# A change to a kernel

A Trainium2 kernel in raw Bass. Each change is traced through the code before it is run; then its result is given, and at the end why.

## The inputs

From the reference program:

~~~python
D_MODEL = 1024
BATCH = 1
SEQ = 256
DEPTH = 2
CHUNK = 64
N_BRANCH = 3
POOL_GROUPS = 4
POOL_GW = 128
POOL_W = POOL_GROUPS * POOL_GW
POOL_WINDOWS = (2, 4, 8, 16)
ML_HEADS = 4
ML_DH = 128
ML_W = ML_HEADS * ML_DH
CONV_W = 4
FOX_HEADS = 8
FOX_DH = 64
FOX_W = FOX_HEADS * FOX_DH
Q_BLOCK = 128
D_FF = 2816
N_EXPERTS = 8
TOP_K = 2
D_FF_EXPERT = 3584
MOE_BLOCK = 128
NORM_EPS = 1e-6
IN_SIZES = (POOL_W, ML_W, ML_W, ML_W, ML_W, ML_HEADS, ML_HEADS, FOX_W, FOX_W, FOX_W, FOX_HEADS, N_BRANCH * D_MODEL)
IN_W = sum(IN_SIZES)
N_DENSE = (DEPTH + 1) // 2
N_MOE = DEPTH // 2
DEPTH_2 = 1
HEAD_DIM = 64
RWKV_HEADS = 6
RWKV_W = RWKV_HEADS * HEAD_DIM
D_DECAY_LORA = 64
D_AAA_LORA = 64
D_GATE_LORA = 128
RWKV_SPLITS = (RWKV_W, RWKV_W, RWKV_W, D_DECAY_LORA, D_AAA_LORA, D_GATE_LORA)
RWKV_COLS = sum(RWKV_SPLITS)
GN_EPS = 64e-5
NSA_Q_HEADS = 6
NSA_KV_GROUPS = 2
NSA_Q_PER_KV = NSA_Q_HEADS // NSA_KV_GROUPS
NSA_W = NSA_Q_HEADS * HEAD_DIM
NSA_N_BRANCH = 3
CMP_LEN = 32
def setup_inputs(seed=0):
    out = dict(first_inputs(seed))
    for name, value in second_inputs(seed + 1).items():
        if name != "x":
            out[name + "_2"] = value
    return out
def setup_inputs(seed=0):
    import zlib
    import numpy as np
    out = dict(_drawn_inputs(seed))
    spreads = {}
    factors = {'ml_b_i': 64.0,
     'post_mix_norm_2': 3.577,
     'pre_ffn_norm_2': 3.566,
     'post_ffn_norm_2': 18.462,
     'rw_k_k_2': 27.071,
     'rw_k_a_2': 4.239,
     'rw_gn_w_2': 4.492,
     'rw_gn_b_2': 5.612,
     'cmp_pe_k_2': 64.0,
     'cmp_pe_v_2': 8.0,
     's5_lam_re_2': 64.0,
     's5_lam_im_2': 26.096,
     's5_log_dt_2': 27.136,
     's5_b_re_2': 37.088,
     's5_b_im_2': 36.808,
     's5_c_re_2': 35.6,
     's5_c_im_2': 36.2,
     'conv_b_2': 3.63,
     'ple_norm_2': 35.787}
    for name, (base, spread) in spreads.items():
        noise = np.random.default_rng([zlib.crc32(name.encode()), seed]).standard_normal(out[name].shape)
        drawn = base * np.exp(spread * noise) if base else spread * noise
        out[name] = __import__('jax').numpy.asarray(drawn.astype(out[name].dtype))
    for name, factor in factors.items():
        out[name] = (out[name] * factor).astype(out[name].dtype)
    return out
~~~

## The kernel

This version passes the check below. Parts that the changes do not touch are left out, as marked.

~~~python
from contextlib import ExitStack
import numpy as np
import concourse.bass as bass
from concourse import mybir
F32 = mybir.dt.float32
I32 = mybir.dt.int32
ALU = mybir.AluOpType
ACT = mybir.ActivationFunctionType
AX = mybir.AxisListType
P = 128
T = 256
TT = T // P
D = 1024
KD = D // P
SLOTS = 7
# ... lines 16 to 32 left out
N_CMP, CMP_LEN, CMP_STRIDE = 15, 32, 16
# ... lines 34 to 36 left out
class Signal:
    def __init__(self, sem):
        self.sem, self.n = sem, 0
    def on(self, ins, by=1):
        ins.then_inc(self.sem, by)
        self.n += by
        return ins
# ... lines 44 to 46 left out
    def step(self, ins, signal=None):
        s = signal or self.own
        s.on(ins)
        self.e.wait_ge(s.sem, s.n)
    def wait(self, signal, n):
        self.e.wait_ge(signal.sem, n)
class Machine:
    def __init__(self, nc, a, ctx):
        self.nc, self.a, self.ctx = nc, a, ctx
        self.names = {}
        self.slots = SLOTS - 1
        sem = lambda name: ctx.enter_context(nc.semaphore(name))
        self.slab_in = [sem(f"slab_in{i}") for i in range(SLOTS)]
        self.slabs_used = sem("slabs_used")
        self.load_in = [sem(f"load_in{i}") for i in range(6)]
# ... lines 62 to 70 left out
        self.ring = self.sb("ring", [P, SLOTS, SLAB])
        self.bank = [ctx.enter_context(nc.psum_tensor(f"bank{i}", [P, 512], F32)) for i in range(8)]
    def sb(self, name, shape, dt=F32, ctx=None):
        self.made = self.names.get(name, 0)
        self.names[name] = self.made + 1
        name = f"{name}_{self.made}" if self.made else name
        return (ctx or self.ctx).enter_context(self.nc.sbuf_tensor(name, shape, dt))
    def signals(self, n):
        got = self.pools[self.turn][self.taken:self.taken + n]
        self.taken += n
        assert len(got) == n, "more semaphores than a pool has"
        return [Signal(s) for s in got]
    def sem(self):
        return self.signals(1)[0].sem
# ... lines 85 to 90 left out
    def add_slab(self, key, src, kt, n):
        self.number[key] = len(self.plan)
        self.plan.append((src, kt, n))
    def slab_view(self, i):
        _, kt, n = self.plan[i]
        return self.ring[:, i % self.slots, 0:kt * n].rearrange("p (k n) -> p k n", k=kt)
# ... lines 97 to 112 left out
    def mm(self, pe, out, lhsT, rhs, start, stop, signal=None, **kw):
        ins = pe.matmul(out, lhsT, rhs, start=start, stop=stop, **kw)
        if signal is not None:
            signal.on(ins)
# ... lines 117 to 121 left out
    def settle(self, pe, signal):
        pe.wait_ge(signal.sem, signal.n)
        if self.owed:
            pe.sem_inc(self.slabs_used, self.owed)
# ... lines 126 to 129 left out
def plan_slabs(m):
    a = m.a
    for l in range(2):
# ... lines 133 to 136 left out
        for h in range(2):
            for b in range(3):
                m.add_slab((l, "gate", b, h), rows(w, C_GATE + b * D + h * 512, 512), KD, 512)
        for h in range(2):
            for b, name in enumerate(("w_br_pool", "w_br_ml", "w_br_fox")):
# ... lines 142 to 144 left out
        if l == 0:
            for s in range(0, D_FF, 512):
# ... lines 147 to 149 left out
                m.add_slab(("ffd", s), a["ff_w_down"][0][s:s + n, :].rearrange("(k p) n -> p k n", p=P), n // P, D)
def plan_second(m):
# ... lines 152 to 158 left out
    for s in range(0, D_FF, 512):
# ... lines 160 to 162 left out
        m.add_slab(("2d", s), a["w_down_2"][0][s:s + n, :].rearrange("(k p) n -> p k n", p=P), n // P, D)
    m.add_slab(("2", "ple"), a["w_ple_2"][0].rearrange("(k p) n -> p k n", p=P), 2, D)
    for h in range(2):
        m.add_slab(("2", "pgate", h), rows(a["w_ple_gate_2"][0], h * 512, 512), KD, 512)
PARAM_ROWS = [
    [("mix_norm_g", 0, 8), ("pool_scale", 0, 4), ("ml_conv_w", 0, 32), ("ml_norm_g", 0, 4), ("ffn_norm_g", 0, 8),
     ("mix_norm_g", 1, 8), ("pool_scale", 1, 4), ("ml_conv_w", 1, 32), ("ml_norm_g", 1, 4), ("ffn_norm_g", 1, 8),
# ... lines 170 to 183 left out
def param_source(a, name, at, n):
    if name in ("conv_w_2", "conv_b_2"):
        v = flat(a[name])
        return v[at * P:(at + n) * P].rearrange("(r p) -> r p", p=P)
    v = flat(a[name]) if at is None else flat(a[name][at])
    return v.rearrange("(r p) -> r p", p=P)
def setup(m):
    nc, a = m.nc, m.a
    m.xT = m.sb("xT", [P, KD, T])
    m.hT = m.sb("hT", [P, KD, T])
    m.ident = m.sb("ident", [P, P])
    m.ones = m.sb("ones", [P, P])
    m.pair_ones = m.sb("pair_ones", [P, P])
    m.dist = m.sb("dist", [P, 384])
    m.cmask = m.sb("cmask", [P, 384])
    m.kmask = m.sb("kmask", [P, 384])
    m.onehot = m.sb("onehot", [8, 8, P])
    m.invcnt = m.sb("invcnt", [P, 16])
    m.eps = m.sb("eps", [P, 2])
    m.rowmod = m.sb("rowmod", [P, 16])
    m.param = m.sb("param", [P, 4, P])
# ... lines 205 to 216 stand in the diff
            for name, at, n in table:
                m.at[(name, at or 0)] = (t, r)
                r += n
            n_tab.append(r)
# ... lines 221 to 253 stand in the diff
                k.step(g.memset(m.cmask[:], 0.0))
                k.step(g.memset(m.kmask[:], 0.0))
                k.step(g.memset(m.eps[:, 0:1], EPS))
                k.step(g.memset(m.eps[:, 1:2], GN_EPS))
                k.step(g.memset(m.rowmod[:], 1.0))
                k.step(g.memset(m.onehot[:], 0.0))
                k.step(g.iota(iota_i[:], pattern=[[1, 16]], base=1, channel_multiplier=0))
                k.step(g.iota(m.dist[:, 0:128], pattern=[[-1, 128]], base=0, channel_multiplier=1,
# ... lines 262 to 269 stand in the diff
                                base=-64, pattern=[[1, P]], channel_multiplier=0))
                for x in (m.dist, m.cmask):
                    for c in (0, 256):
                        k.step(g.affine_select(out=x[:, c:c + P], in_=x[:, c:c + P], compare_op=ALU.is_ge, fill=BIG,
                                        base=0, pattern=[[-1, P]], channel_multiplier=1))
                for c in (0, 256):
                    k.step(g.affine_select(out=m.kmask[:, c:c + P], in_=m.kmask[:, c:c + P], compare_op=ALU.is_ge, fill=-BIG,
                                    base=0, pattern=[[1, P]], channel_multiplier=-1))
                k.step(g.affine_select(out=m.onehot[:], in_=m.onehot[:], compare_op=ALU.not_equal, fill=1.0, base=0,
                                pattern=[[-1, 8], [0, P]], channel_multiplier=1))
                k.step(g.affine_select(out=m.rowmod[:, 0:8], in_=m.rowmod[:, 0:8], compare_op=ALU.is_ge, fill=0.0, base=0,
                                       pattern=[[-16, 8]], channel_multiplier=1))
                k.step(g.affine_select(out=m.rowmod[:, 0:8], in_=m.rowmod[:, 0:8], compare_op=ALU.is_ge, fill=0.0, base=15,
                                       pattern=[[16, 8]], channel_multiplier=-1), consts)
# ... lines 284 to 318 stand in the diff
        rstd = m.sb("norm_rstd", [P, T], ctx=ctx)
        sq_ready, sum_ready, root_ready, vchain = m.signals(4)
        with nc.Block() as block:
            @block.scalar
            def _(act):
                act.activation(sq[:], src, ACT.Square).then_inc(sq_ready.sem, 1)
                act.wait_ge(sum_ready.sem, 1)
                act.activation(rstd[:], m.bank[7][:, 0:T], ACT.Sqrt, scale=1.0 / width, bias=m.eps[:, 0:1]).then_inc(root_ready.sem, 1)
            @block.tensor
            def _(pe):
                pe.wait_ge(sq_ready.sem, 1)
                for k in range(tiles):
                    m.mm(pe, m.bank[7][:, 0:T], m.ones[:], sq[:, k, :], k == 0, k == tiles - 1,
                         sum_ready if k == tiles - 1 else None)
            @block.vector
            def _(v):
                k_ = Engine(v, vchain.sem)
                v.wait_ge(root_ready.sem, 1)
                k_.step(v.reciprocal(rstd[:], rstd[:]))
                for k in range(tiles):
                    to = dst[:, k, :] if add_to is None else sq[:, k, :]
                    ins = v.scalar_tensor_tensor(out=to, in0=src[:, k, :], scalar=par(m, name, l, k), in1=rstd[:],
                                                 op0=ALU.mult, op1=ALU.mult)
# ... lines 342 to 347 stand in the diff
        m.end_block()
def projections(m, jobs, evacuate, vector_extra=None, extra=None):
    nc = m.nc
    pair_ready, pair_out = m.signals(2)
    pairs = []
    for j, (key, rhs, kt, outs) in enumerate(jobs):
        for q in range(0, len(outs), 2):
            pairs.append((j, q, key, rhs, kt, outs[q:q + 2], q + 2 >= len(outs)))
    with nc.Block() as block:
        @block.tensor
        def _(pe):
            for i, (j, q, key, rhs, kt, outs, last) in enumerate(pairs):
# ... lines 360 to 362 left out
                for h, (c, n) in enumerate(outs):
# ... lines 364 to 371 left out
        def _(v):
            for i, (j, q, key, rhs, kt, outs, last) in enumerate(pairs):
                v.wait_ge(pair_ready.sem, i + 1)
                for h, (c, n) in enumerate(outs):
                    ins = evacuate(v, j, q + h, m.bank[i % 4][0:n, h * T:(h + 1) * T])
                pair_out.on(ins)
        @block.sync
        def _(sp):
            m.prefetch(sp)
        if extra:
            extra(block)
    m.end_block()
def token_major(m, jobs):
    nc = m.nc
    ready, out = m.signals(2)
    with nc.Block() as block:
        @block.tensor
        def _(pe):
            i = 0
            for key, dst, c0, n in jobs:
                w = m.slab(pe, key)
                for t in range(TT):
                    if i >= 4:
                        pe.wait_ge(out.sem, i - 3)
                    for k in range(KD):
                        m.mm(pe, m.bank[i % 4][:, 0:n], m.hT[:, k, t * P:(t + 1) * P], w[:, k, c0:c0 + n], k == 0,
# ... lines 398 to 402 left out
        def _(v):
            i = 0
            for key, dst, c0, n in jobs:
                for t in range(TT):
                    v.wait_ge(ready.sem, i + 1)
                    out.on(v.tensor_copy(dst[:, t, :], m.bank[i % 4][:, 0:n]))
                    i += 1
        @block.sync
        def _(sp):
            m.prefetch(sp)
# ... lines 413 to 415 left out
class GateLogits:
# ... lines 417 to 419 left out
    def start(self, places, per_move=1):
        self.places, self.per_move = places, per_move
        self.made0, self.moved0 = self.made, self.moved
        self.ready, self.out = self.m.signals(2)
    def make(self, pe):
# ... lines 425 to 427 left out
        bank, c = self.places[i % len(self.places)]
        before = i // self.per_move * self.per_move + self.per_move - len(self.places)
        if before > 0 and i % self.per_move == 0:
            pe.wait_ge(self.out.sem, before)
        for k in range(KD):
            m.mm(pe, m.bank[bank][:, c:c + T], w[:, k, t * P:(t + 1) * P], m.hT[:, k, :], k == 0, k == KD - 1,
# ... lines 434 to 437 left out
    def move(self, act):
        n, i = self.per_move, self.moved - self.moved0
        act.wait_ge(self.ready.sem, i + n)
        bank, c = self.places[i % len(self.places)]
        part, at = divmod(self.moved, 8)
        act.activation(self.logits[part][:, at:at + n, :],
                       self.m.bank[bank][:, c:c + n * T].rearrange("p (c n) -> p c n", c=n), ACT.Copy).then_inc(self.out.sem, n)
        self.moved += n
def mixing(m, l):
    nc, a = m.nc, m.a
    rmsnorm(m, m.xT[:], m.hT, "mix_norm_g", l)
    with ExitStack() as ctx:
        sb = lambda name, shape: m.sb(f"{name}_{l}", shape, ctx=ctx)
# ... lines 451 to 459 left out
        with ExitStack() as c2:
            raw = m.sb(f"qk_raw_{l}", [P, 8, CONV_W - 1 + T], ctx=c2)
            wsm = m.sb(f"w_small_{l}", [P, KD, 16], ctx=c2)
            wgrp = m.sb(f"w_grp_{l}", [P, 4, P], ctx=c2)
            dT = m.sb(f"pool_d_{l}", [P, 4, T], ctx=c2)
            cs = m.sb(f"pool_cs_{l}", [P, 4, T], ctx=c2)
            def small_loads(block):
                @block.scalar
                def _(act):
                    w = a["w_in"][l]
                    act.dma_start(wsm[:, :, 0:8], rows(w, C_MLI, 8)).then_inc(m.load_in[2], 16)
# ... lines 471 to 476 stand in the diff
                if j < 3:
                    return v.tensor_copy(raw[:, (j - 1) * 4 + n, CONV_W - 1:], ps)
            projections(m, [((l, "pool"), m.hT, KD, tiles_of(4)), ((l, "mlq"), m.hT, KD, tiles_of(4)),
                            ((l, "mlk"), m.hT, KD, tiles_of(4))], put, extra=small_loads)
            token_major(m, [((l, "mlv"), mv, 0, 512)])
            def put(v, j, n, ps):
                if j == 1:
                    return v.tensor_scalar(fq[:, n, :], ps, FOX_DH ** -0.5, None, ALU.mult)
                if j < 3:
                    return v.tensor_copy((mo, fq, fk)[j][:, n, :], ps)
                to, b = ((gi, m.small[0:4, l:l + 1]), (gf, m.small[0:4, 2 + l:3 + l]), (ff, m.small[0:8, 4 + l:5 + l]))[j - 3]
                return v.tensor_scalar(to[:], ps, b, None, ALU.add)
            projections(m, [((l, "mlo"), m.hT, KD, tiles_of(4)), ((l, "fxq"), m.hT, KD, tiles_of(4)),
                            ((l, "fxk"), m.hT, KD, tiles_of(4)), (wsm, m.hT, KD, [(0, 4)]), (wsm, m.hT, KD, [(4, 4)]),
                            (wsm, m.hT, KD, [(8, 8)])], put)
# ... lines 492 to 504 left out
        projections(m, [((l, "out", h), merged, KD, tiles_of(4)) for h in range(2)],
                    lambda v, j, n, ps: v.tensor_tensor(m.xT[:, 4 * j + n, :], m.xT[:, 4 * j + n, :], ps, ALU.add))
def local_mixers(m, l, u, cs, dT, wgrp, y_pool, raw, acc, qk, mo, gi, gf, ff, gates):
    nc = m.nc
    with ExitStack() as ctx:
# ... lines 510 to 512 left out
        vchain, achain, d_ready, pool_ready, conv_ready, exp_ready, ln_ready, one_in, plus_ready = m.signals(9)
        gates.start([(6, 0), (7, 0)])
        with nc.Block() as block:
            @block.gpsimd
            def _(g):
                g.memset(one[:], 1.0).then_inc(one_in.sem, 1)
            @block.vector
            def _(v):
                k = Engine(v, vchain.sem)
                v.memset(raw[:, :, 0:CONV_W - 1], 0.0)
                for g, w in enumerate(POOL_WINDOWS):
                    k.step(v.tensor_tensor_scan(cs[:, g, :], u[:, g, :], u[:, g, :], 0.0, ALU.add, ALU.bypass))
                for g, w in enumerate(POOL_WINDOWS):
                    k.step(v.tensor_tensor(dT[:, g, w:], cs[:, g, w:], cs[:, g, 0:T - w], ALU.subtract))
                for g, w in enumerate(POOL_WINDOWS):
# ... lines 528 to 530 left out
                for g, w in enumerate(POOL_WINDOWS):
                    ins = v.tensor_tensor(dT[:, g, 0:w], dT[:, g, 0:w], u[:, g, 0:w], ALU.subtract)
                k.step(ins, d_ready)
                for tap in range(CONV_W):
                    for t in range(8):
                        w = par(m, "ml_conv_w", l, tap * 8 + t)
                        src = raw[:, t, tap:tap + T]
                        if tap == 0:
                            ins = v.tensor_scalar(acc[:, t, :], src, w, None, ALU.mult)
                        else:
                            ins = v.scalar_tensor_tensor(out=acc[:, t, :], in0=src, scalar=w, in1=acc[:, t, :],
# ... lines 542 to 550 left out
                plus_ready.on(ins)
# ... lines 552 to 580 left out
            def _(pe):
                for _ in range(2):
                    gates.make(pe)
                pe.wait_ge(d_ready.sem, 1)
                for g in range(4):
                    m.mm(pe, m.bank[g // 2][:, (g % 2) * T:(g % 2 + 1) * T], wgrp[:, g, :], dT[:, g, :], True, True,
                         pool_ready if g == 3 else None)
                for _ in range(6):
                    gates.make(pe)
            @block.sync
            def _(sp):
                m.prefetch(sp)
        m.end_block()
def mlstm(m, l, ctx, qk, mv, mo, gi, gf, y_ml, gates):
    nc = m.nc
    sb = lambda name, shape: m.sb(f"{name}_{l}", shape, ctx=ctx)
# ... lines 597 to 605 left out
    vchain, achain, stats, gt_ready, gt_out, bc_ready, e_ready, w_ready, qk_ready, p_ready, nd_ready, h_ready, sq_ready, \
        ms_ready, rs_ready, floor_ready, den_ready, head_out = m.signals(18)
# ... lines 608 to 691 left out
        def _(sp):
            m.prefetch(sp)
    m.end_block()
def attention(m, name, ctx, heads, put, gates=None, extra=None):
# ... lines 696 to 705 left out
    with nc.Block() as block:
        @block.tensor
        def _(pe):
# ... lines 709 to 722 left out
            for i in range(n):
# ... lines 724 to 733 left out
                pe.transpose(m.bank[2 + b][:, T:384], X[:, b, T:384], m.ident[:]).then_inc(pt_ready.sem, 1)
# ... lines 735 to 770 left out
        if extra:
            extra(block)
# ... lines 773 to 788 left out
        def _(sp):
            m.prefetch(sp)
    m.end_block()
def merge(m, l, ctx, ys, gates, merged):
    nc = m.nc
    tmp = m.sb(f"gated_{l}", [P, 2, T], ctx=ctx)
    br_ready, sig_ready, br_out, vchain = m.signals(4)
    order = [(hf, b, t) for hf in range(2) for b in range(3) for t in range(4)]
    with nc.Block() as block:
        @block.tensor
        def _(pe):
            for i, (hf, b, t) in enumerate(order):
# ... lines 801 to 810 left out
        def _(act):
            for g in range(len(order) // 4):
                part = gates[g // 2][:, g % 2 * 4:g % 2 * 4 + 4, :]
                act.activation(part, part, ACT.Sigmoid).then_inc(sig_ready.sem, 1)
        @block.vector
        def _(v):
            k = Engine(v, vchain.sem)
            for i, (hf, b, t) in enumerate(order):
# ... lines 819 to 825 left out
                else:
                    k.step(v.tensor_tensor(tmp[:, i % 2, :], gates[i // 8][:, i % 8, :], ps, ALU.mult), br_out)
                    k.step(v.tensor_tensor(to, to, tmp[:, i % 2, :], ALU.add))
        @block.sync
        def _(sp):
            m.prefetch(sp)
    m.end_block()
def gated_ffn(m, name, pname, l, keys, act_tile, act_tile_v, tail, extra_bufs):
    nc = m.nc
    nf = D_FF // P
    pair_ready, sig_ready, act_ready, down_done, y_ready, vchain, achain = m.signals(7)
    with ExitStack() as ctx:
# ... lines 838 to 840 left out
        sg = dict(conv=m.signals(1)[0], pair=pair_ready, sig=sig_ready, act=act_ready, down=down_done)
        with nc.Block() as block:
            @block.tensor
            def _(pe):
# ... lines 845 to 854 left out
                for f in range(nf):
                    if f >= 4:
                        pe.wait_ge(act_ready.sem, f - 3)
                    for h in range(2):
                        w = slab(h, f)
                        for k in range(KD):
                            m.mm(pe, m.bank[f % 4][:, h * T:(h + 1) * T], w[:, k, (f % 4) * P:(f % 4 + 1) * P],
                                 m.hT[:, k, :], k == 0, k == KD - 1, pair_ready if h and k == KD - 1 else None)
# ... lines 863 to 869 left out
            def _(act_e):
                k = Engine(act_e, achain.sem)
                for f in range(nf):
                    act_tile(act_e, k, f, m.bank[f % 4], gate[:, f % 2, :], bufs, sg)
# ... lines 874 to 876 left out
                for f in range(nf):
                    if f >= 4:
                        v.wait_ge(down_done.sem, f - 3)
                    act_tile_v(v, k, f, m.bank[f % 4], gate[:, f % 2, :], act[:, f % 4, :], bufs, sg)
                v.wait_ge(down_done.sem, nf)
                for q in range(4):
                    tail(v, q, m.bank[4 + q][:].rearrange("p (c n) -> p c n", c=2))
            @block.sync
            def _(sp):
# ... lines 886 to 892 stand in the diff
            act.wait_ge(sg["act"].sem, f - 1)
        act.activation(gate, bank[:, 0:T], ACT.Silu).then_inc(sg["sig"].sem, 1)
    def times_up(v, k, f, bank, gate, act, bufs, sg):
        v.wait_ge(sg["sig"].sem, f + 1)
        v.tensor_tensor(act, gate, bank[:, T:2 * T], ALU.mult).then_inc(sg["act"].sem, 1)
    def tail(v, q, ps):
        v.tensor_tensor(m.xT[:, 2 * q:2 * q + 2, :], m.xT[:, 2 * q:2 * q + 2, :], ps, ALU.add)
    gated_ffn(m, "ffn", None, 0, ("ffg", "ffu", "ffd"), silu, times_up, tail, [])
def conv_ffn(m):
    rmsnorm(m, m.xT[:], m.hT, "pre_ffn_norm_2")
# ... lines 903 to 913 left out
        for h, to in ((0, bufs[0][:, f % 2, :]), (1, bufs[1][:, 0, :])):
# ... lines 915 to 923 left out
    def tail(v, q, ps):
        v.tensor_copy(m.hT[:, 2 * q:2 * q + 2, :], ps)
    gated_ffn(m, "cffn", None, 0, ("2g", "2u", "2d"), gelu, conv, tail, [("cgate", [P, 2, T]), ("cup", [P, 1, T])])
    rmsnorm(m, m.hT[:], None, "post_ffn_norm_2", add_to=m.xT)
# ... lines 928 to 933 left out
def plan_experts(m):
    a = m.a
    for e in range(N_EXPERTS):
        for w, (b0, nb) in enumerate(WAVES):
            for key, name in (("eg", "moe_w_gate"), ("eu", "moe_w_up")):
                for q in range(KD // 2):
                    src = a[name][0, e, q * 2 * P:(q + 1) * 2 * P, b0 * P:(b0 + nb) * P]
                    m.add_slab((key, e, w, q), src.rearrange("(k p) n -> p k n", p=P), 2, nb * P)
        for w, (b0, nb) in enumerate(WAVES):
            for q in range(nb // 4):
                f = (b0 + 4 * q) * P
                m.add_slab(("ed", e, w, q), a["moe_w_down"][0, e, f:f + 4 * P, :].rearrange("(k p) n -> p k n", p=P), 4, D)
class Experts:
    def __init__(self, m, ctx):
        self.m = m
        sb = lambda name, shape, dt=F32: m.sb(f"moe_{name}", shape, dt, ctx=ctx)
        spare = m.ring[:, SLOTS - 1, :]
        self.h_tok = spare[:, 0:TT * D].rearrange("p (t n) -> p t n", t=TT)
        self.wd, self.yx = spare[:, 2 * D:3 * D], spare[:, 3 * D:4 * D]
# ... lines 953 to 966 left out
        self.actT = [sb(f"actT{w}", [P, GRP, nb, 32]) for w, (b0, nb) in enumerate(WAVES)]
# ... lines 968 to 973 left out
def moe(m):
    rmsnorm(m, m.xT[:], m.hT, "ffn_norm_g", 1)
# ... lines 976 to 980 left out
def route(m, x):
    nc, a = m.nc, m.a
    with ExitStack() as ctx:
        sb = lambda name, shape, dt=F32: m.sb(f"route_{name}", shape, dt, ctx=ctx)
# ... lines 985 to 989 left out
        vchain, gchain, consts, lg_ready, mask_ready, pos_ready, e_ready, top_ready, hturn = m.signals(9)
        with nc.Block() as block:
            @block.sync
            def _(sp):
                sp.dma_start(wr[:], a["moe_w_router"][0].rearrange("(k p) e -> p k e", p=P)).then_inc(m.load_in[3], 16)
                m.prefetch(sp)
            @block.gpsimd
            def _(g_):
                k = Engine(g_, gchain.sem)
                k.step(g_.memset(tri[:], 1.0))
                k.step(g_.affine_select(out=tri[:], in_=tri[:], compare_op=ALU.is_gt, fill=0.0, base=0,
                                        pattern=[[1, P]], channel_multiplier=-1))
                k.step(g_.iota(x.iota[:], pattern=[[1, P]], base=0, channel_multiplier=0,
                               allow_small_or_imprecise_dtypes=True), consts)
                k.step(g_.iota(x.slot[:], pattern=[[32, GRP]], base=0, channel_multiplier=1,
# ... lines 1005 to 1007 left out
                k.step(g_.iota(x.slotx[:, 0:2 * N_EXPERTS], pattern=[[0, N_EXPERTS], [P, 2]], base=CAP, channel_multiplier=1,
                               allow_small_or_imprecise_dtypes=True))
                k.step(g_.memset(x.slotx[:, N_CO - 1:N_CO], -5.0))
                for i, (pattern, base) in enumerate((([[1, 2 * N_EXPERTS]], 1), ([[1, 2 * N_EXPERTS]], 0),
                                                     ([[1, N_EXPERTS], [0, 2]], 0))):
                    k.step(g_.iota(x.ids[:, i, :], pattern=pattern, base=base, channel_multiplier=0,
# ... lines 1014 to 1016 left out
                k.step(g_.iota(x.stepf[:, 2 * N_STEPS + 1:3 * N_STEPS], pattern=[[0, N_EXTRA], [1, D_FFE // P]], base=0,
                               channel_multiplier=0, allow_small_or_imprecise_dtypes=True))
            @block.tensor
            def _(pe):
                pe.wait_ge(m.load_in[3], 16)
                for t in range(TT):
                    for k in range(KD):
                        ins = pe.matmul(m.bank[0][:, 8 * t:8 * t + 8], m.hT[:, k, t * P:(t + 1) * P], wr[:, k, :],
                                        start=(k == 0), stop=(k == KD - 1))
                ins.then_inc(lg_ready.sem, 1)
                for j in range(TT * KD):
                    t, k = divmod(j, KD)
                    pe.transpose(m.bank[1 + j // 4][:, (j % 4) * P:(j % 4 + 1) * P], m.hT[:, k, t * P:(t + 1) * P],
                                 m.ident[:]).then_inc(hturn.sem, 1)
                pe.wait_ge(mask_ready.sem, 1)
                pe.wait_ge(consts.sem, 1)
# ... lines 1033 to 1049 left out
            def _(v):
# ... lines 1051 to 1069 left out
                v.wait_ge(consts.sem, 1)
# ... lines 1071 to 1289 left out
        def _(sp):
            m.prefetch(sp)
    m.end_block()
def extra_jobs(m, x):
# ... lines 1294 to 1304 left out
    with nc.Block() as block:
        @block.sync
        def _(sp):
            m.prefetch(sp)
            src = [a[f"moe_w_{n}"][0].rearrange("e (k p) (f n) -> p e f k n", p=P, n=P) for n in ("gate", "up")]
            down = a["moe_w_down"][0].rearrange("e (f p) n -> p e f n", p=P)
            sp.sem_inc(added.sem, 1)
# ... lines 1312 to 1375 left out
def chunk_masks(m, ctx):
# ... lines 1377 to 1380 left out
    with ExitStack() as c2:
# ... lines 1382 to 1384 left out
        with nc.Block() as block:
            @block.gpsimd
            def _(g):
# ... lines 1388 to 1393 left out
                for i in range(7):
                    w = 2 ** i
                    v = blocks[:, i, :].rearrange("p (j w) -> p j w", w=w)
                    k.step(g.affine_select(out=v, in_=v, compare_op=ALU.is_ge, fill=0.0, base=0,
                                           pattern=[[-w, P // w], [0, w]], channel_multiplier=1))
                    k.step(g.affine_select(out=v, in_=v, compare_op=ALU.is_ge, fill=0.0, base=w - 1,
                                           pattern=[[w, P // w], [0, w]], channel_multiplier=-1))
                k.step(g.affine_select(out=up[:], in_=up[:], compare_op=ALU.is_gt, fill=0.0, base=0, pattern=[[1, P]],
                                       channel_multiplier=-1))
                k.step(g.affine_select(out=incl[:], in_=incl[:], compare_op=ALU.is_ge, fill=0.0, base=0, pattern=[[1, P]],
                                       channel_multiplier=-1), g_done)
# ... lines 1405 to 1415 left out
            def _(sp):
                m.prefetch(sp)
        m.end_block()
    return levels, strict, incl, reset
def rwkv(m, mixT):
    nc, a_ = m.nc, m.a
    with ExitStack() as ctx:
        sb = lambda name, shape: m.sb(f"rw_{name}", shape, ctx=ctx)
# ... lines 1424 to 1427 left out
        with ExitStack() as c2:
            raw = m.sb("rw_raw", [P, 11, 1 + T], ctx=c2)
            base = [0, 3, 6, 9]
# ... lines 1431 to 1449 left out
def rwkv_prepare(m, ctx, raw, rw, sw, av, g, t3, dc, reset):
# ... lines 1451 to 1458 left out
    with nc.Block() as block:
        @block.sync
        def _(sp):
            sp.dma_start(w2[0:64, :], a_["rw_w2_2"][0]).then_inc(m.load_in[4], 16)
            sp.dma_start(w2[64:128, :], a_["rw_a2_2"][0]).then_inc(m.load_in[4], 16)
            sp.dma_start(g2[:], a_["rw_g2_2"][0]).then_inc(m.load_in[4], 16)
            m.prefetch(sp)
        @block.vector
        def _(v):
# ... lines 1468 to 1495 left out
            for p in range(3):
                src = half(7, p) if p < 2 else half(6, 1)
# ... lines 1498 to 1528 left out
        def _(pe):
            pe.wait_ge(m.load_in[4], 48)
# ... lines 1531 to 1549 left out
def rwkv_turn(m, vch, beta, kappa, alpha, vt, bt, kt, LT, strict):
    nc = m.nc
    lt_ready, turned, out = m.signals(3)
    sets = [(src, dst, t) for src, dst in ((vch, vt), (beta, bt), (kappa, kt)) for t in range(TT)]
    with nc.Block() as block:
        @block.tensor
        def _(pe):
            head_products(m, pe, beta, alpha, 0, lt_ready)
            for i, (src, dst, t) in enumerate(sets):
                b = (4 + i) % 8
                if b < 4:
                    pe.wait_ge(out.sem, 4)
                for p in range(3):
                    ins = pe.transpose(m.bank[b][:, p * P:(p + 1) * P], src[:, p, t * P:(t + 1) * P], m.ident[:])
                ins.then_inc(turned.sem, 1)
        @block.vector
        def _(v):
            for q in range(4):
                v.wait_ge(lt_ready.sem, q + 1)
                out.on(masked_out(m, v, 0, LT, q, strict))
            for i, (src, dst, t) in enumerate(sets):
                v.wait_ge(turned.sem, i + 1)
                v.tensor_copy(dst[:, t, :], m.bank[(4 + i) % 8][:, 0:RW_W])
        @block.sync
        def _(sp):
            m.prefetch(sp)
# ... lines 1576 to 1591 left out
def rwkv_invert(m, LT, LM, PP, X, XT, levels):
    nc = m.nc
    x_in, lm_ready, p_ready, p_out, dx_ready, x_out = m.signals(6)
    b4 = lambda b: m.bank[b][:].rearrange("p (a n) -> p a n", a=4)
    with nc.Block() as block:
        @block.vector
        def _(v):
            idt = m.ident[:].rearrange("p (a n) -> p a n", a=1).broadcast_to([P, 12, P])
            v.tensor_copy(X[:], idt)
            v.tensor_copy(XT[:], idt).then_inc(x_in.sem, 1)
# ... lines 1602 to 1614 left out
        def _(pe):
            pe.wait_ge(x_in.sem, 1)
# ... lines 1617 to 1635 left out
        def _(sp):
            m.prefetch(sp)
    m.end_block()
def rwkv_products(m, alpha, beta, kappa, rho, KT, QB, QK, strict, incl):
# ... lines 1640 to 1642 left out
    with nc.Block() as block:
        @block.tensor
        def _(pe):
            for i, (keys, queries, dst, mask) in enumerate(jobs):
                if i == 2:
                    pe.wait_ge(out.sem, 4)
                head_products(m, pe, keys, queries, 4 * (i % 2), ready)
        @block.vector
        def _(v):
            for i, (keys, queries, dst, mask) in enumerate(jobs):
                for q in range(4):
                    v.wait_ge(ready.sem, 4 * i + q + 1)
                    masked_out(m, v, 4 * (i % 2), dst, q, mask).then_inc(out.sem, 1)
        @block.sync
        def _(sp):
            m.prefetch(sp)
# ... lines 1659 to 1726 left out
        def _(sp):
            m.prefetch(sp)
# ... lines 1729 to 1735 left out
        def _(pe):
            for p in range(3):
                ins = pe.matmul(m.bank[p // 2][:, (p % 2) * T:(p % 2 + 1) * T], m.pair_ones[:], O[:, p, :], start=True, stop=True)
            ins.then_inc(mean_ready.sem, 1)
            pe.wait_ge(sq_ready.sem, 1)
            for p in range(3):
                ins = pe.matmul(m.bank[2 + p // 2][:, (p % 2) * T:(p % 2 + 1) * T], m.pair_ones[:], sq[:, p, :], start=True,
                                stop=True)
            ins.then_inc(var_ready.sem, 1)
        @block.scalar
        def _(act):
            act.wait_ge(d_ready.sem, 1)
            act.activation(sq[:], O[:], ACT.Square).then_inc(sq_ready.sem, 1)
            act.wait_ge(var_ready.sem, 1)
            for p in range(3):
                ins = act.activation(sq[:, p, :], m.bank[2 + p // 2][:, (p % 2) * T:(p % 2 + 1) * T], ACT.Sqrt,
                                     scale=1.0 / HD, bias=m.eps[:, 1:2])
            ins.then_inc(root.sem, 1)
# ... lines 1754 to 1770 left out
        def _(sp):
            m.prefetch(sp)
# ... lines 1773 to 1791 left out
        sb = lambda name, shape: m.sb(name, shape, ctx=ctx)
# ... lines 1793 to 1828 left out
        def _(v):
            v.tensor_tensor(mixT[:, 3:6, :], mixT[:, 3:6, :], ob[:], ALU.add)
        @block.sync
        def _(sp):
            m.prefetch(sp)
# ... lines 1834 to 1875 left out
        def _(sp):
            m.prefetch(sp)
    m.end_block()
def nsa_constants(m, ctx, kv, gl, swap, gsel, gb):
    nc = m.nc
    gchain, c_done, sig, ready, out = m.signals(5)
    with nc.Block() as block:
        @block.gpsimd
        def _(g):
# ... lines 1885 to 1887 left out
            for base in (64, -64):
                k.step(g.affine_select(out=swap[:], in_=swap[:], compare_op=ALU.not_equal, fill=1.0, base=base,
                                       pattern=[[-1, P]], channel_multiplier=1))
            v = gsel[:].rearrange("r (p b) (h n) -> r p b h n", p=3, h=2)
            for p in range(3):
                k.step(g.affine_select(out=v[:, p], in_=v[:, p], compare_op=ALU.not_equal, fill=1.0, base=-6 * p,
                                       pattern=[[-1, 3], [-3, 2], [0, 64]], channel_multiplier=1),
                       c_done if p == 2 else None)
        @block.scalar
        def _(act):
            act.activation(gl[:], gl[:], ACT.Sigmoid).then_inc(sig.sem, 1)
        @block.tensor
        def _(pe):
            pe.wait_ge(c_done.sem, 1)
            for j in range(4):
                pe.matmul(m.bank[j // 2][:, (j % 2) * T:(j % 2 + 1) * T], swap[:], kv[:, j, :], start=True, stop=True)\
                    .then_inc(ready.sem, 1)
            pe.wait_ge(sig.sem, 1)
            for j in range(9):
                pe.matmul(m.bank[2 + j // 2][:, (j % 2) * T:(j % 2 + 1) * T], gsel[:, j, :], gl[:], start=True, stop=True)\
                    .then_inc(ready.sem, 1)
        @block.vector
        def _(v):
            v.wait_ge(ready.sem, 13)
            for b in range(2):
                v.tensor_copy(kv[:, 4 + 2 * b:6 + 2 * b, :], m.bank[b][:].rearrange("p (a n) -> p a n", a=2))
            for b in range(4):
                v.tensor_copy(gb[:, 2 * b:2 * b + 2, :], m.bank[2 + b][:].rearrange("p (a n) -> p a n", a=2))
            v.tensor_copy(gb[:, 8, :], m.bank[6][:, 0:T])
        @block.sync
        def _(sp):
            m.prefetch(sp)
    m.end_block()
def nsa_compressed(m, ctx, q, kv, gb, mixT):
    nc, a = m.nc, m.a
    nm = CMP_LEN // 2
    sb = lambda name, shape: m.sb(f"cmp_{name}", shape, ctx=ctx)
# ... lines 1925 to 1937 left out
    with nc.Block() as block:
        @block.sync
        def _(sp):
            for i, x in enumerate("kv"):
                sp.dma_start(w1[i][:], a[f"cmp_w1_{x}_2"][0].rearrange("(m p) h -> p m h", p=P)).then_inc(w_in.sem, 16)
                sp.dma_start(w2[i][:], a[f"cmp_w2_{x}_2"][0]).then_inc(w_in.sem, 16)
            m.prefetch(sp)
        @block.gpsimd
        def _(g):
            k = Engine(g, gchain.sem)
            k.step(g.iota(dist[:], pattern=[[P, TT], [-CMP_STRIDE, N_CMP]], base=-(CMP_LEN - 1), channel_multiplier=1,
                          allow_small_or_imprecise_dtypes=True), d_ready)
            k.step(g.memset(mask[:], 1.0))
            k.step(g.affine_select(out=dist[:], in_=dist[:], compare_op=ALU.is_ge, fill=BIG, base=-(CMP_LEN - 1),
                                   pattern=[[P, TT], [-CMP_STRIDE, N_CMP]], channel_multiplier=1))
            k.step(g.affine_select(out=mask[:], in_=mask[:], compare_op=ALU.is_ge, fill=0.0, base=-(CMP_LEN - 1),
                                   pattern=[[P, TT], [-CMP_STRIDE, N_CMP]], channel_multiplier=1), c_done)
        @block.vector
        def _(v):
            k = Engine(v, vchain.sem)
            for x in range(2):
                name = ("cmp_pe_k_2", "cmp_pe_v_2")[x]
                for g in range(2):
                    for e in range(2):
                        rows_ = slice(64 * e, 64 * e + 64)
                        src = kv[rows_, x + (0 if g == e else 4), :].rearrange("p (n c e) -> p n c e", c=8, e=2)
# ... lines 1964 to 1999 left out
        def _(act):
            act.wait_ge(h_ready.sem, 1)
            act.activation(hid[:, :, 0:N_CMP], m.bank[0][:, 0:64].rearrange("p (a n) -> p a n", a=4)[:, :, 0:N_CMP],
                           ACT.Gelu_apprx_tanh).then_inc(hid_ready.sem, 1)
            act.wait_ge(s_in.sem, 1)
            act.activation(S[:, :, 0:N_CMP], S[:, :, 0:N_CMP], ACT.Exp).then_inc(x_ready.sem, 1)
# ... lines 2006 to 2046 left out
class S5:
    def __init__(self, m, ctx, us, mixT):
        self.m, self.us, self.mixT = m, us, mixT
        sb = lambda name, shape: m.sb(f"s5_{name}", shape, ctx=ctx)
# ... lines 2051 to 2056 left out
        self.table = m.ring[:, SLOTS - 1, :].rearrange("p (a t n) -> p a t n", a=2, t=NT)
    def prepare(self):
# ... lines 2059 to 2063 left out
        with ExitStack() as ctx:
# ... lines 2065 to 2072 left out
            with nc.Block() as block:
                @block.sync
                def _(sp):
                    sp.dma_start(ldt[:], a["s5_log_dt_2"][0:1, :].broadcast_to([P, S5_G])).then_inc(dt_in.sem, 16)
# ... lines 2077 to 2085 left out
                def _(g):
                    k = Engine(g, gchain.sem)
                    k.step(g.memset(gm[:], 1.0))
                    k.step(g.memset(gm[0:64, 1:2], 0.0))
                    k.step(g.memset(gm[64:128, 0:1], 0.0))
                    k.step(g.iota(tcol[:], pattern=[[1, T]], base=0, channel_multiplier=0,
                                  allow_small_or_imprecise_dtypes=True), c_done)
# ... lines 2093 to 2179 left out
    def scan(self):
        m, us, mixT, NT, BT, CT, wglu = self.m, self.us, self.mixT, self.NT, self.BT, self.CT, self.wglu
        nc = m.nc
        with ExitStack() as ctx:
# ... lines 2184 to 2189 left out
            with nc.Block() as block:
# ... lines 2191 to 2250 left out
                def _(g):
                    for t in range(NT):
# ... lines 2253 to 2256 left out
                        g.tensor_tensor(post[:, b, 2, :], z[:, b, 0, :], self.table[:, 0, t, :], ALU.mult).then_inc(gchain.sem, 1)
                        g.wait_ge(gchain.sem, t + 1)
                        g.tensor_tensor(post[:, b, 3, :], z[:, b, 1, :], self.table[:, 1, t, :], ALU.mult).then_inc(g_ready.sem, 1)
                @block.scalar
                def _(act):
                    for t in range(NT):
                        act.activation(self.table[:, :, t, :], self.table[:, :, t, :], ACT.Sin, scale=2.0 * PI_INSIDE).then_inc(trig.sem, 1)
                    act.wait_ge(y_in.sem, 1)
                    act.activation(us[:], gl[:], ACT.Gelu_apprx_tanh).then_inc(gelu.sem, 1)
                    act.wait_ge(glu_ready.sem, 1)
                    act.activation(gl[:], m.bank[3][:].rearrange("p (a n) -> p a n", a=2), ACT.Sigmoid).then_inc(sg_ready.sem, 1)
                @block.sync
                def _(sp):
                    m.prefetch(sp)
# ... lines 2271 to 2275 left out
        k.step(v.scalar_tensor_tensor(out=x, in0=t, scalar=-part, in1=x, op0=ALU.mult, op1=ALU.add))
    k.step(v.tensor_scalar(x, x, PI_INSIDE, -PI_INSIDE, ALU.min, ALU.max), signal)
def ple(m):
    nc, a = m.nc, m.a
    with ExitStack() as ctx:
# ... lines 2281 to 2284 left out
        p_in, turned = m.signals(2)
        with nc.Block() as block:
            @block.sync
            def _(sp):
                sp.dma_start(pin[:], a["p_2"][0, 0].rearrange("(t p) d -> p t d", p=P)).then_inc(p_in.sem, 16)
                m.prefetch(sp)
            @block.tensor
            def _(pe):
                pe.wait_ge(p_in.sem, 16)
                for k in range(PLE // P):
                    for t in range(TT):
                        ins = pe.transpose(m.bank[0][:, k * T + t * P:k * T + (t + 1) * P], pin[:, t, k * P:(k + 1) * P], m.ident[:])
                ins.then_inc(turned.sem, 1)
            @block.vector
            def _(v):
                v.wait_ge(turned.sem, 1)
                v.tensor_copy(pT[:], m.bank[0][:].rearrange("p (k n) -> p k n", k=2))
# ... lines 2302 to 2309 left out
            def _(act):
                act.activation(g[:], g[:], ACT.Sigmoid).then_inc(sig_ready.sem, 1)
            @block.vector
            def _(v):
                k = Engine(v, vchain.sem)
                v.wait_ge(sig_ready.sem, 1)
                k.step(v.tensor_tensor(e[:], e[:], g[:], ALU.mult))
                v.tensor_tensor(m.xT[:], m.xT[:], e[:], ALU.add)
            @block.sync
            def _(sp):
                m.clear_last(sp)
# ... lines 2321 to 2342 left out
def finish(m):
    nc, a = m.nc, m.a
    with ExitStack() as ctx:
        y = m.sb("y_out", [P, TT, D], ctx=ctx)
        turned, copied, stored = m.signals(3)
        with nc.Block() as block:
            @block.tensor
            def _(pe):
                for j in range(TT * KD):
                    t, k = divmod(j, KD)
                    pe.transpose(m.bank[j // 4][:, (j % 4) * P:(j % 4 + 1) * P], m.xT[:, k, t * P:(t + 1) * P],
                                 m.ident[:]).then_inc(turned.sem, 1)
            @block.vector
            def _(v):
                for q in range(4):
                    v.wait_ge(turned.sem, 4 * q + 4)
                    v.tensor_copy(y[:, q // 2, (q % 2) * 512:(q % 2 + 1) * 512], m.bank[q][:]).then_inc(copied.sem, 1)
            @block.sync
            def _(sp):
                out = a["out"][0].rearrange("(t p) d -> p t d", p=P)
                for t in range(TT):
                    sp.wait_ge(copied.sem, 2 * t + 2)
                    sp.dma_start(out[:, t, :], y[:, t, :]).then_inc(stored.sem, 16)
                sp.wait_ge(stored.sem, 16 * TT)
# ... lines 2367 to 2379 left out
~~~

## The check

Each version is built for the chip and then run in the instruction-level simulator with its race detector on. The run must end, and the outputs must be finite and agree with the reference within bounds. A version can fail by a data race, a semaphore race, a deadlock, NaN or inf, wrong values, a read of memory that it has not written, or a refusal by the build. The simulator fills memory that was never written with NaN and refuses most reads of bytes that still belong to an earlier tile. The race detector takes semaphore waits and drains, with what follows from them, as order. Queue order serves between TensorE's matmuls and transposes, except in the row-tile case below; on another engine it does not order a compute instruction's write after an earlier compute instruction's read, whatever the distance. It also counts as data races, when nothing orders them, two engines on one PSUM bank and 32-partition quadrant, reads included; two matmuls from different row tiles of one tiling mode into one bank and quadrant; and two Pool instructions in which different Q7 cores both read or both write the same 16 partitions, the cores being counted from each operand's start partition. A wait on an engine's compute instruction covers its earlier compute instructions. Most reads of SBUF or PSUM bytes last written under another tensor's name are refused, padding included.

## Change 1, to the kernel above

~~~diff
--- before.py
+++ after.py
@@ -205,12 +205,12 @@
     m.small = m.sb("small", [8, 8])
     m.rbias = m.sb("rbias", [P, 8])
     m.zeros = m.sb("zeros", [P, P])
+    m.ptab = ptab = m.ring[:, SLOTS - 1, 0:4 * P].rearrange("p (t n) -> p t n", t=4)
     m.at = {}
     with ExitStack() as ctx:
         xin = m.sb("xin", [P, TT, D], ctx=ctx)
-        ptab = m.sb("ptab", [P, 4, P], ctx=ctx)
         iota_i = m.sb("iota_i", [P, 16], I32, ctx=ctx)
-        chain, consts, x_in, p_in, t_done, v_done = m.signals(6)
+        chain, consts, t_done, v_done = m.signals(4)
         n_tab = []
         for t, table in enumerate(PARAM_ROWS):
             r = 0
@@ -221,33 +221,20 @@
         with nc.Block() as block:
             @block.sync
             def _(sp):
-                sp.dma_start(xin[:], a["x"][0].rearrange("(t p) d -> p t d", p=P)).then_inc(m.load_in[0], 16)
+                for t in range(TT):
+                    sp.dma_start(xin[:, t, :], a["x"][0, t * P:(t + 1) * P, :]).then_inc(m.load_in[0], 16)
                 m.issue(sp, m.slots)
             @block.scalar
             def _(act):
-                n = 0
                 act.wait_ge(consts.sem, 1)
-                for t, table in enumerate(PARAM_ROWS):
-                    r = 0
-                    for name, at, k in table:
-                        act.dma_start(ptab[r:r + k, t, :], param_source(a, name, at, k)).then_inc(m.load_in[1], 16)
-                        r += k
-                        n += 16
-                for l in range(2):
-                    act.dma_start(m.small[0:4, l:l + 1], a["ml_b_i"][l:l + 1, :].rearrange("a h -> h a")).then_inc(m.load_in[1], 16)
-                    act.dma_start(m.small[0:4, 2 + l:3 + l], a["ml_b_f"][l:l + 1, :].rearrange("a h -> h a")).then_inc(m.load_in[1], 16)
-                    act.dma_start(m.small[0:8, 4 + l:5 + l], a["fox_b_f"][l:l + 1, :].rearrange("a h -> h a")).then_inc(m.load_in[1], 16)
-                    n += 48
-                act.dma_start(m.rbias[:], a["moe_b_router"][0:1, :].broadcast_to([P, 8])).then_inc(m.load_in[1], 16)
-                n += 16
-                act.wait_ge(m.load_in[1], n)
-                act.wait_ge(m.load_in[0], 16)
-                act.sem_inc(x_in.sem, 1)
+                m.table_rows = load_table(m, act, 0)
             @block.gpsimd
             def _(g):
                 k = Engine(g, chain.sem)
-                k.step(g.memset(ptab[:], 0.0), consts)
+                k.step(g.memset(ptab, 0.0), consts)
                 k.step(g.memset(m.ident[:], 0.0))
+                k.step(g.affine_select(out=m.ident[:], in_=m.ident[:], compare_op=ALU.not_equal, fill=1.0, base=0,
+                                       pattern=[[-1, P]], channel_multiplier=1), consts)
                 k.step(g.memset(m.ones[:], 1.0))
                 k.step(g.memset(m.zeros[:], 0.0))
                 k.step(g.memset(m.pair_ones[:], 1.0))
@@ -262,8 +249,6 @@
                               allow_small_or_imprecise_dtypes=True))
                 k.step(g.iota(m.dist[:, 128:384], pattern=[[-1, 256]], base=128, channel_multiplier=1,
                        allow_small_or_imprecise_dtypes=True))
-                k.step(g.affine_select(out=m.ident[:], in_=m.ident[:], compare_op=ALU.not_equal, fill=1.0, base=0,
-                                       pattern=[[-1, P]], channel_multiplier=1))
                 k.step(g.affine_select(out=m.pair_ones[0:64, :], in_=m.pair_ones[0:64, :], compare_op=ALU.is_ge, fill=0.0,
                                 base=63, pattern=[[-1, P]], channel_multiplier=0))
                 k.step(g.affine_select(out=m.pair_ones[64:128, :], in_=m.pair_ones[64:128, :], compare_op=ALU.is_ge, fill=0.0,
@@ -284,35 +269,62 @@
             @block.tensor
             def _(pe):
                 pe.wait_ge(consts.sem, 2)
-                pe.wait_ge(x_in.sem, 1)
-                for t in range(4):
-                    ins = pe.transpose(m.bank[0][:, t * P:(t + 1) * P], ptab[:, t, :], m.ident[:])
-                    t_done.on(ins)
                 for t in range(TT):
+                    pe.wait_ge(m.load_in[0], 16 * (t + 1))
                     for k in range(KD):
                         j = t * KD + k
                         ins = pe.transpose(m.bank[1 + j // 4][:, (j % 4) * P:(j % 4 + 1) * P],
                                            xin[:, t, k * P:(k + 1) * P], m.ident[:])
                         t_done.on(ins)
+                pe.wait_ge(m.load_in[1], 16 * m.table_rows)
+                t_done.on(pe.transpose(m.bank[0][:, 0:P], ptab[:, 0, :], m.ident[:]))
             @block.vector
             def _(v):
                 k = Engine(v, v_done.sem)
-                v.wait_ge(t_done.sem, 4)
-                v.tensor_copy(m.param[:], m.bank[0][:].rearrange("p (t r) -> p t r", t=4))
                 for j in range(4):
-                    v.wait_ge(t_done.sem, 4 + 4 * (j + 1))
+                    v.wait_ge(t_done.sem, 4 * (j + 1))
                     t, c = j // 2, (j % 2) * 4
                     v.tensor_copy(m.xT[:, c:c + 4, t * P:(t + 1) * P],
                                   m.bank[1 + j][:].rearrange("p (k n) -> p k n", k=4))
-                v.wait_ge(consts.sem, 2)
+                v.wait_ge(t_done.sem, 17)
+                v.tensor_copy(m.param[:, 0, :], m.bank[0][:, 0:P])
+                v.wait_ge(consts.sem, 3)
                 k.step(v.tensor_copy(m.invcnt[:], iota_i[:]))
                 k.step(v.reciprocal(m.invcnt[:], m.invcnt[:]))
                 k.step(v.tensor_reduce(m.rowmod[:, 8:10], m.rowmod[:, 0:8].rearrange("p (a b) -> p b a", b=2), AX.X, ALU.add))
         m.end_block()
+def load_table(m, act, t):
+    r = 0
+    for name, at, k in PARAM_ROWS[t]:
+        act.dma_start(m.ptab[r:r + k, t, :], param_source(m.a, name, at, k)).then_inc(m.load_in[1], 16)
+        r += k
+    return len(PARAM_ROWS[t])
+def load_rest(m, act):
+    a = m.a
+    for l in range(2):
+        act.dma_start(m.small[0:4, l:l + 1], a["ml_b_i"][l:l + 1, :].rearrange("a h -> h a")).then_inc(m.load_in[0], 16)
+        act.dma_start(m.small[0:4, 2 + l:3 + l], a["ml_b_f"][l:l + 1, :].rearrange("a h -> h a")).then_inc(m.load_in[0], 16)
+        act.dma_start(m.small[0:8, 4 + l:5 + l], a["fox_b_f"][l:l + 1, :].rearrange("a h -> h a")).then_inc(m.load_in[0], 16)
+    for t in range(1, 4):
+        m.table_rows += load_table(m, act, t)
+    act.dma_start(m.rbias[:], a["moe_b_router"][0:1, :].broadcast_to([P, 8])).then_inc(m.load_in[1], 16)
+    act.wait_ge(m.load_in[0], 16 * (TT + 6))
+def turn_rest(m, block):
+    turned, = m.signals(1)
+    @block.tensor
+    def _(pe):
+        pe.wait_ge(m.load_in[1], 16 * (m.table_rows + 1))
+        for t in range(1, 4):
+            ins = pe.transpose(m.bank[0][:, t * P:(t + 1) * P], m.ptab[:, t, :], m.ident[:])
+        ins.then_inc(turned.sem, 1)
+    @block.vector
+    def _(v):
+        v.wait_ge(turned.sem, 1)
+        v.tensor_copy(m.param[:, 1:4, :], m.bank[0][:, P:4 * P].rearrange("p (t r) -> p t r", t=3))
 def par(m, name, at=0, j=0, n=1):
     t, r = m.at[(name, at)]
     return m.param[:, t, r + j:r + j + n]
-def rmsnorm(m, src, dst, name, l=0, tmp=None, add_to=None, tiles=KD, width=D):
+def rmsnorm(m, src, dst, name, l=0, tmp=None, add_to=None, tiles=KD, width=D, extra=None):
     nc = m.nc
     with ExitStack() as ctx:
         sq = m.sb("norm_sq", [P, tiles, T], ctx=ctx)
@@ -342,6 +354,8 @@
                     if add_to is not None:
                         k_.step(ins)
                         v.tensor_tensor(add_to[:, k, :], add_to[:, k, :], sq[:, k, :], ALU.add)
+            if extra:
+                extra(m, block)
             @block.sync
             def _(sp):
                 m.prefetch(sp)
@@ -471,6 +485,8 @@
                     act.dma_start(wsm[:, :, 8:16], rows(w, C_FXF, 8)).then_inc(m.load_in[2], 16)
                     act.dma_start(wgrp[:], a["pool_w_grp"][l].rearrange("g c d -> c g d")).then_inc(m.load_in[2], 16)
                     act.wait_ge(m.load_in[2], 48 * (l + 1))
+                    if l == 0:
+                        load_rest(m, act)
             def put(v, j, n, ps):
                 if j == 0:
                     return v.tensor_copy(u[:, n, :], ps)
@@ -886,7 +902,7 @@
                 m.prefetch(sp)
         m.end_block()
 def dense_ffn(m):
-    rmsnorm(m, m.xT[:], m.hT, "ffn_norm_g", 0)
+    rmsnorm(m, m.xT[:], m.hT, "ffn_norm_g", 0, extra=turn_rest)
     def silu(act, k, f, bank, gate, bufs, sg):
         act.wait_ge(sg["pair"].sem, f + 1)
         if f >= 2:
~~~

### Trace

1. The hunks, in order.
- setup, first hunk: `ptab` stops being its own SBUF tensor and becomes `m.ring[:, SLOTS - 1, 0:4 * P]`. Signals x_in and p_in go (6 to 4).
- setup, sync: x loads as two DMAs, both incrementing `m.load_in[0]` by 16.
- setup, scalar: only table 0 is loaded, on `m.load_in[1]`. The closing waits and `x_in` go.
- setup, gpsimd: the identity `affine_select` moves up and increments `consts`. The final increment becomes the third.
- setup, tensor and vector: x is transposed first (banks 1 to 4), then table 0 (bank 0). Vector waits become 4, 8, 12, 16, 17, and `consts` 3.
- New `load_table`, `load_rest` and `turn_rest`; `rmsnorm` gains `extra`; `small_loads` calls `load_rest` at l == 0; `dense_ffn` passes `turn_rest`.

2. Does the moved `ptab` collide with slabs? SLOTS = 7 and `self.slots = SLOTS - 1` = 6, so `slab_view` uses `i % self.slots`, slots 0 to 5. Table columns 0:512 lie in slot 6. The printed users of slot 6 are `Experts` and `S5.table`, while the last table read is in `dense_ffn`, layer 0. `Experts` proves that a slot holds at least 4096 columns, so bounds hold. The name is `ring` for the memset, DMAs and transposes alike. The printed lines show no overlap.

3. Are unused table rows finite? `k.step(g.memset(ptab, 0.0), consts)` covers 128 partitions by 512 columns, and scalar begins with `act.wait_ge(consts.sem, 1)`. The table DMAs therefore follow the memset. PE waits for `consts` 2 before its first transpose, and the later block also comes after that memset. The zeros remain in rows without a parameter, so this read is initialised.

4. Is the identity complete at `consts` 2? `step` signals on the instruction and Pool waits for that value. Ptab memset gives 1. The ident memset is waited through `chain`. The new `affine_select` gives 2, and the last rowmod select gives 3. Vector's `v.wait_ge(consts.sem, 3)` covers `iota_i` and rowmod. All consumers match the new counts.

5. Do bank copies follow their writes? For t = 0, k = 0 to 7, j = 0 to 7 writes banks 1 and 2, and `t_done` reaches 8. For t = 1, j = 8 to 15 writes banks 3 and 4 and reaches 16. The table transpose reaches 17. Vector waits 4 for bank 1, 8 for bank 2, 12 for bank 3, 16 for bank 4 and 17 for bank 0. No read shares a bank with a pending write.

6. Does PE wait for the right x bytes? Sync issues:
`sp.dma_start(xin[:, t, :], a["x"][0, t * P:(t + 1) * P, :]).then_inc(m.load_in[0], 16)` for t = 0 and t = 1, with no wait between. PE issues `pe.wait_ge(m.load_in[0], 16 * (t + 1))`.
For t = 0 the threshold is 16. Both DMAs are in flight, and together they can supply 32 increments.
Each 128-partition copy can use 16 engines, each posting one increment when its own share lands. The Trainium skill's page "DMA: Bandwidth & Descriptors" says completion is not FIFO per issuing engine, and that two in-flight DMAs sharing a semaphore can fill each other's count.
Concrete schedule: 15 engines finish DMA 0 and one of those also finishes its share of DMA 1. The semaphore is 16 while the remaining engine's share of `xin[:, 0, :]` is absent. PE starts transposing tile 0. The wait at 16 can thus be met by different increments.

7. Does another line close this? `consts` orders only Pool's work. The removed `act.wait_ge(m.load_in[0], 16)` with `x_in` waited for one whole-tensor DMA, when 16 was the full count. The new t = 1 wait at 32 is a full count but comes after tile 0's eight transposes. Placing both DMAs on SP does not make a count of 16 mean that DMA 0 has completed. The suspicion stands for threshold 16.

8. Is `m.load_in[1]` similarly exposed? In setup only table 0 increments it, and PE waits for `16 * m.table_rows`, the total issued so far. In `load_rest`, tables 1 to 3 add their DMAs and rbias adds one. `turn_rest` waits for `16 * (m.table_rows + 1)`, again the total. No intermediate count is used. Whether left-out lines wait on it is not shown.

9. Is `m.small` ready for the gate biases? Six DMAs add 96 to the 32 from x, and scalar waits `16 * (TT + 6)` = 128, the total. Setup's PE had consumed 32 earlier. The reads come in the next `projections` call, after `token_major`; that wait precedes them.

10. Are late parameters read early? Up to and including `dense_ffn`'s norm, layer 0 asks for mix_norm_g, pool_scale, ml_conv_w, ml_norm_g and ffn_norm_g at 0, all printed in the first row list, table 0. `param[:, 1:4, :]` is written inside the ffn norm while that norm reads only table 0. Rbias is included in `turn_rest`'s count, before routing.

11. Does `turn_rest` disturb the norm? It writes bank 0 columns 128:512; the norm uses bank 7. Vector waits on `turned` before reading bank 0. PE finishes the norm sum before waiting on the tables, so vector can finish its norm work and no circular wait is visible. The second tensor and vector bodies in one Block rest on builder behaviour that is not printed; nothing shown refuses them. The signal is taken from the same pool, one beyond the norm's four.

12. Weighing: the table move, delayed parameters and renumbered `consts` hold on the printed lines. The fault is the intermediate wait at 16 on a semaphore incremented by two unordered DMAs in the first block. It is a property of the program rather than of one lucky schedule, and it is met before all later changes. The data exposure on `xin` follows from the same wait; the ambiguous semaphore condition comes first. The forecast is a semaphore race.

Verdict before the run: it fails with a semaphore race (chance of passing: 13 in 100).

### Result

The version failed with a semaphore race.

~~~text
SemaphoreRace: PE (I-148) waits for semaphore $108 load_in0 >= 16, which can be met by SP (I-52) (incremented it to 16) and also by SP (I-53) (incremented it to 32): on hardware the wait may pass after either.
~~~

## Trying a fix

Step 6 of the trace found this. `load_in0` is `m.load_in[0]`; PE's wait at 16 is tile 0's. SP's I-52 and I-53 are the two x copies, raising it to 16 and 32. Each x copy is therefore given its own semaphore.

~~~diff
--- before.py
+++ after.py
@@ -211,5 +211,5 @@
         xin = m.sb("xin", [P, TT, D], ctx=ctx)
         iota_i = m.sb("iota_i", [P, 16], I32, ctx=ctx)
-        chain, consts, t_done, v_done = m.signals(4)
+        chain, consts, t_done, v_done, *x_in = m.signals(4 + TT)
         n_tab = []
         for t, table in enumerate(PARAM_ROWS):
@@ -223,5 +223,5 @@
             def _(sp):
                 for t in range(TT):
-                    sp.dma_start(xin[:, t, :], a["x"][0, t * P:(t + 1) * P, :]).then_inc(m.load_in[0], 16)
+                    sp.dma_start(xin[:, t, :], a["x"][0, t * P:(t + 1) * P, :]).then_inc(x_in[t].sem, 16)
                 m.issue(sp, m.slots)
             @block.scalar
@@ -271,5 +271,5 @@
                 pe.wait_ge(consts.sem, 2)
                 for t in range(TT):
-                    pe.wait_ge(m.load_in[0], 16 * (t + 1))
+                    pe.wait_ge(x_in[t].sem, 16)
                     for k in range(KD):
                         j = t * KD + k
@@ -309,5 +309,5 @@
         m.table_rows += load_table(m, act, t)
     act.dma_start(m.rbias[:], a["moe_b_router"][0:1, :].broadcast_to([P, 8])).then_inc(m.load_in[1], 16)
-    act.wait_ge(m.load_in[0], 16 * (TT + 6))
+    act.wait_ge(m.load_in[0], 16 * 6)
 def turn_rest(m, block):
     turned, = m.signals(1)
~~~

Each x copy now raises its own semaphore, so a full count of 16 names one tile. Setup takes six pool signals, as before the change. `m.load_in[0]` then receives only the six bias loads, 96 in all, which `load_rest` awaits. The remaining risks are the second tensor and vector bodies in the norm's Block, and left-out lines that may count on `m.load_in[0]`. Neither looks likely to fail. Chance of passing: 85 in 100.

The patched version passed the check.

The pass confirms that a wait of 16 on each tile's own semaphore removes the race, and that 96 is a full count for the bias loads. The patch cures the fault and keeps both x copies in flight, at the price of two more pool signals. A semaphore for each copy is not the only cure: by the same rule a wait by PE for the full 32 on the shared semaphore before tile 0's transposes would also be unambiguous, but tile 0 would then wait for both copies (not run). Left-out lines using `m.load_in[0]` were a guess in the forecast; the pass shows no trouble there. The patched version was not run on a chip.

## Why change 1 failed

The message and the Trainium skill's DMA page give the deciding rule: completions of two DMAs in flight on one semaphore can fill each other's count, so a wait below the total issued does not say that a given load has landed, unless every transfer that it does not count is ordered after the wait, or after the increments that the wait counts. A chip is therefore exposed too (not run). Before the change, one whole-tensor load was waited at its full 16 and passed to PE through `x_in`.

The trace in hindsight. The forecast was right. Step 6 decided it, with the 15 + 1 count, and step 7 rightly found that neither `consts` nor the wait at 32 helps tile 0. The total of 128 in step 9 held for the failing version: 2 x loads and 6 small loads at 16 each.

The patched version keeps the ring-resident table, the `consts` waits of 2 and 3, and the second tensor and vector bodies in one Block, so its pass settles the builder doubt of step 11 and the slot 6 doubt of step 2 for the check. Step 8 left unseen waits on `m.load_in[1]` open; the same pass closes that for the check. Step 10 showed only part of the parameter reads, the rest being left out.

To carry over. When several DMAs raise one semaphore, check each wait below the total issued so far: on Trainium2 such a threshold does not say which transfer landed unless every transfer that it does not count is ordered after the wait, or after the increments that the wait counts.
